# A change to a kernel

A Trainium2 kernel in Tile. Each change is traced through the code before it is run; then its result is given, and at the end why.

## The inputs

From the reference program:

~~~python
D_MODEL = 1024
BATCH = 1
SEQ = 256
DEPTH = 1
DEC_BATCH = 1
DEC_SEQ = 2048
PAST_LEN = 128
D_MIX = D_MODEL
HEAD_DIM = 64
N_Q_HEADS = (D_MIX // 2) // HEAD_DIM
N_KV_HEADS = 2
Q_PER_KV = N_Q_HEADS // N_KV_HEADS
D_ATTN = N_Q_HEADS * HEAD_DIM
D_KV = N_KV_HEADS * HEAD_DIM
D_LRU = D_MIX - D_ATTN
N_LRU_BLOCKS = 8
LRU_BLOCK = D_LRU // N_LRU_BLOCKS
LRU_C = 8.0
CONV_W = 4
CONV_PAD = (2, 1)
D_IN = D_ATTN + 2 * D_KV + 2 * D_LRU
D_FF = 4 * D_MODEL
GRID_W = 64
ROPE_HALF = HEAD_DIM // 2
ROPE_THETA = 10000.0
Q_BLOCK = 128
EPS = 1e-6
kernel_name = "hymba_rglru_axial_gqa_encoder"
_drawn_inputs = setup_inputs
def setup_inputs(seed: int = 0) -> dict:
    key = jax.random.key(seed)
    ks = jax.random.split(key, 20)
    f32 = jnp.float32
    def nrm(k, shape, scale):
        return jax.random.normal(k, shape, f32) * scale
    a0 = jax.random.uniform(ks[12], (DEPTH, 2, D_LRU), f32, minval=0.9, maxval=0.999)
    return {
        "x_prompt": nrm(ks[0], (BATCH, SEQ, D_MODEL), 1.0),
        "x_sample": nrm(ks[1], (DEC_BATCH, DEC_SEQ, D_MODEL), 1.0),
        "norm_mix_g": 1.0 + nrm(ks[2], (DEPTH, D_MODEL), 0.02),
        "w_in": nrm(ks[3], (DEPTH, D_MODEL, D_IN), D_MODEL ** -0.5),
        "q_norm_g": 1.0 + nrm(ks[4], (DEPTH, HEAD_DIM), 0.02),
        "k_norm_g": 1.0 + nrm(ks[5], (DEPTH, HEAD_DIM), 0.02),
        "conv_w": nrm(ks[6], (DEPTH, CONV_W, D_LRU), CONV_W ** -0.5),
        "conv_b": nrm(ks[7], (DEPTH, D_LRU), 0.01),
        "lru_wa": nrm(ks[8], (DEPTH, 2, N_LRU_BLOCKS, LRU_BLOCK, LRU_BLOCK), LRU_BLOCK ** -0.5),
        "lru_ba": nrm(ks[9], (DEPTH, 2, D_LRU), 0.01),
        "lru_wx": nrm(ks[10], (DEPTH, 2, N_LRU_BLOCKS, LRU_BLOCK, LRU_BLOCK), LRU_BLOCK ** -0.5),
        "lru_bx": nrm(ks[11], (DEPTH, 2, D_LRU), 0.01),
        "lru_lambda": jnp.log(a0) - jnp.log1p(-a0),
        "w_out": nrm(ks[13], (DEPTH, D_MIX, D_MODEL), D_MIX ** -0.5),
        "norm_mlp_g": 1.0 + nrm(ks[14], (DEPTH, D_MODEL), 0.02),
        "w_up": nrm(ks[15], (DEPTH, D_MODEL, D_FF), D_MODEL ** -0.5),
        "w_down": nrm(ks[16], (DEPTH, D_FF, D_MODEL), D_FF ** -0.5),
        "norm_final_g": 1.0 + nrm(ks[17], (D_MODEL,), 0.02),
    }
def setup_inputs(seed=0):
    import zlib
    import numpy as np
    out = dict(_drawn_inputs(seed))
    spreads = {}
    factors = {'norm_mix_g': 4.647,
     'q_norm_g': 8.0,
     'k_norm_g': 8.0,
     'lru_ba': 36.691,
     'lru_bx': 33.948,
     'norm_mlp_g': 10.885,
     'norm_final_g': 8.213,
     'conv_b': 6.241}
    for name, (base, spread) in spreads.items():
        noise = np.random.default_rng([zlib.crc32(name.encode()), seed]).standard_normal(out[name].shape)
        drawn = base * np.exp(spread * noise) if base else spread * noise
        out[name] = __import__('jax').numpy.asarray(drawn.astype(out[name].dtype))
    for name, factor in factors.items():
        out[name] = (out[name] * factor).astype(out[name].dtype)
    return out
~~~

## The kernel

This version passes the check below. Parts that the changes do not touch are left out, as marked.

~~~python
import itertools
import math
from contextlib import ExitStack
import numpy as np
import concourse.bass as bass
import concourse.tile as tile
from concourse import mybir
from concourse._compat import with_exitstack
from concourse.masks import make_identity
F32 = mybir.dt.float32
FR = mybir.dt.float32r
AF = mybir.ActivationFunctionType
ALU = mybir.AluOpType
AX = mybir.AxisListType
PSUM = bass.MemoryType.PSUM
P = 128
D = 1024
KC = D // P
SEQ = 256
DEC = 2048
T = SEQ + DEC
NT = 512
EPS = 1e-6
NFF = 32
G = 4
NG = NFF // G
RAW_AT = 13
EVERY = 5
LRU_EVERY = 1
EVAC = 300
REST_PACE = 8
ORDER_S = [0, 6, 1, 10, 7, 2, 11, 8, 3, 12, 9, 13, 4, 5]
ORDER_T = [6, 4, 5, 7, 0, 1, 8, 2, 3, 9, 10, 11, 12, 13]
AHEAD = [4, 3, 3]
WBUFS = [3, 3, 3]
POOL_SUB = 3
PA_AT = 2
PA_END = 12
SWAP16 = [(i + 16) % 32 for i in range(32)]
V_GMIX, V_GMLP, V_GFIN = 0, 8, 16
V_QG, V_QGS, V_KG, V_KGS = 24, 25, 26, 27
V_CW, V_CB = 28, 44
V_BA, V_BX, V_LAM = 48, 56, 64
NV = 72
def f32(ap):
    return ap.bitcast(F32)
class Ticks:
    def __init__(self):
        self.active = []
    def spawn(self, g):
        self.active.append(g)
        return g
    def tick(self):
        for g in list(self.active):
            if next(g, self) is self:
                self.active.remove(g)
    def drain(self):
        while self.active:
            self.tick()
@with_exitstack
def trunk(ctx, tc, xT, w_in, w_out, w_up, w_down, vecs, wa, wx, cos, sin, outT):
# ... lines 62 to 67 left out
    gtt = nc.gpsimd.tensor_tensor
    scan = nc.vector.tensor_tensor_scan
    load = nc.sync.dma_start
    store = nc.sync.dma_start
    def loadr(out, src):
        load(f32(out), src)
    ticks = Ticks()
    tick, spawn = ticks.tick, ticks.spawn
    const = ctx.enter_context(tc.tile_pool(name="const", bufs=1))
    dram = ctx.enter_context(tc.tile_pool(name="dram", bufs=1, space=bass.MemoryType.DRAM))
    def dtile(shape, name):
        return dram.tile(shape, F32, name=name, tag=name)
    def ctile(shape, name, dt=F32):
        return const.tile(shape, dt, name=name, tag=name)
    vec = ctile([P, NV], "vec")
    load(vec, vecs)
    def vcol(i):
        return vec[:, i:i + 1]
# ... lines 86 to 91 left out
    segs = [("p", 0, SEQ)] + [(f"s{i}", SEQ + NT * i, NT) for i in range(4)]
# ... lines 93 to 96 left out
    r_d = {r: dtile([4, 2, P, n], f"r_d{r}") for r, n in (("p", SEQ), ("s", DEC))}
    gel_d = {r: dtile([4, P, n], f"gel_d{r}") for r, n in (("p", SEQ), ("s", DEC))}
    sp_d = [[dtile([P, DEC], f"sp{i}_d{c}") for i in range(3)] for c in range(4)]
    hb_d = [dtile([P, DEC], f"hb_d{c}") for c in range(4)]
    x2_d = {r: dtile([8, P, n], f"x2_d{r}") for r, _, n in segs}
    class WStream:
        def __init__(self, pool, srcs, saved, ahead, bufs, copy, sub):
            self.pool, self.srcs, self.ahead, self.copy, self.sub = pool, srcs, ahead, copy, sub
            self.saved = saved
            self.bufs = dict(zip(("wf", "wh", "wl"), bufs))
            self.at = [0, 0, 0]
            self.f, self.h, self.l = {}, {}, {}
            self.kept = {}
        def _tile(self, tag, dt, i):
            return self.pool.tile([P, 512], dt, tag=tag, name=f"{tag}_{i}", bufs=self.bufs[tag])
        def load(self, end):
            while self.at[0] < end:
                i = self.at[0]
                hi, _, first = self.saved[i]
                if first or hi is None:
                    self.f[i] = self._tile("wf", F32, i)
                    load(self.f[i], self.srcs[i])
                self.at[0] += 1
        def advance(self, now):
            self.load(min(now + self.ahead[0], len(self.srcs)))
            for st, a in list(enumerate(self.ahead))[1:]:
                while self.at[st] < min(now + a, len(self.srcs)):
                    i = self.at[st]
                    if i in self.kept:
                        tile_ = self.kept[i][st - 1]
                    else:
                        tile_ = self._tile(("wh", "wl")[st - 1], FR, i)
                    hi, lo, first = self.saved[i]
                    if st == 1:
                        self.h[i] = tile_
                        if i in self.f:
                            self.copy(i)(tile_, self.f[i])
                            if first and hi is not None:
                                store(hi, f32(tile_))
                        else:
                            loadr(tile_, hi)
                    else:
                        self.l[i] = tile_
                        f = self.f.pop(i, None)
                        if first:
                            self.sub(i)(tile_, f, f32(self.h[i]), op=ALU.subtract)
                            store(lo, f32(tile_))
                        else:
                            loadr(tile_, lo)
                    self.at[st] += 1
        def __getitem__(self, ik):
            i, k = ik
            s = slice(P * k, P * k + P)
            return self.h[i][:, s], self.l[i][:, s]
    def faster(g, every):
        for i, _ in enumerate(g):
            if i % (every + 1) != every:
                yield
    def evac(dst, src, r):
        with tc.high_priority(offset=EVAC):
            tt(dst, src, r, op=ALU.mult)
    def halves(src):
        return [src[:, 0:512], src[:, 512:1024]]
    def mm3(ps, wh, wl, xh, xl, first, last):
        mm(ps, wh, xh, start=first, stop=False)
        mm(ps, wh, xl, start=False, stop=False)
        mm(ps, wl, xh, start=False, stop=last)
    def rsqrt_newton(ps, r, w, mul):
        act(r, ps, AF.Abs_reciprocal_sqrt, bias=eps)
        mul(w, r, r, op=ALU.mult)
        stt(out=w, in0=ps, scalar=EPS, in1=w, op0=ALU.add, op1=ALU.mult)
        stt(out=r, in0=w, scalar=3.0, in1=r, op0=ALU.subtract, op1=ALU.mult)
    order_s, order_t = ORDER_S, ORDER_T
    keys = [("i", m, e) for m in order_s + order_t for e in range(2)]
    n1 = len(keys)
    for _ in segs:
        for m in range(0, KC, 2):
            keys += [("o", m + e, b) for b in range(2) for e in range(2)]
        keys += [(step, e) for step in up_down() for e in range(2)]
    srcs, saved, scratch = [], [], {}
    for key in keys:
# ... lines 178 to 184 left out
        srcs.append(halves(w)[e])
        first = key not in scratch
        if first:
            scratch[key] = [dtile([P, 512], f"w{t}_d{len(scratch)}") if t == "l" or key[0] == "i" else None
                            for t in ("h", "l")]
        saved.append((*scratch[key], first))
    nb = (len(srcs) - n1) // len(segs)
    wp = ctx.enter_context(tc.tile_pool(name="w", bufs=1))
    ws = WStream(wp, srcs, saved, AHEAD, WBUFS, lambda i: nc.vector.tensor_copy if i < 6 else nc.scalar.copy,
                 lambda i: gtt if n1 <= i < n1 + nb and i % POOL_SUB else tt)
    ps_m = ctx.enter_context(tc.tile_pool(name="psm", bufs=1, space=PSUM))
    banks = [itertools.cycle(("m0", "m1", "m2"))]
    def mm_tile(name):
        return ps_m.tile([P, NT], F32, tag=next(banks[0]), name=name)
# ... lines 199 to 207 left out
    def load_keys(r, k1, k2, o, n):
        for k, i in ((k1[0:64], 0), (k1[64:128], 1), (k2[0:64], 0)):
            loadr(k[:, :, o:o + n], k_d[r][i, :, o:o + n].rearrange("(a p) n -> p a n", a=2))
    def load_cat(r, t0, n, up):
        cat = []
        for i in range(4):
            c4 = up.tile([P, G, n], FR, tag=f"u{i % 2}", name=f"cat{i}")
            src = a_d[r][:, i] if i < 2 else r_d["p" if r == "p" else "s"][:, i - 2, :, t0:t0 + n]
            loadr(c4, src.rearrange("c p n -> p c n"))
            cat.append(c4)
        return cat
    with ExitStack() as c1:
        hp = c1.enter_context(tc.tile_pool(name="h1", bufs=2))
        cp = c1.enter_context(tc.tile_pool(name="c1", bufs=1))
        xs_ = right.enter_context(ExitStack())
        xp = xs_.enter_context(tc.tile_pool(name="x1", bufs=KC, side="right"))
        sb = c1.enter_context(tc.tile_pool(name="s1", bufs=1))
        sl = c1.enter_context(tc.tile_pool(name="sl1", bufs=2))
        lr = c1.enter_context(tc.tile_pool(name="lru", bufs=1))
        ps_a = c1.enter_context(tc.tile_pool(name="psa1", bufs=1, space=PSUM))
        ps_g = c1.enter_context(tc.tile_pool(name="psg1", bufs=3, space=PSUM))
        ones_h = cp.tile([P, P], F32, name="ones_h")
        nc.vector.memset(ones_h, 0.0)
        nc.vector.memset(ones_h[0:64, 0:64], 1.0 / 64)
        nc.vector.memset(ones_h[64:128, 64:128], 1.0 / 64)
        def load_x(t0, n, xs):
            for k in range(KC):
                load(xs[k], xT[k * P:(k + 1) * P, t0:t0 + n])
            return xs
        def x_tiles(tag):
            return [xp.tile([P, NT], F32, tag=tag, name="x") for _ in range(KC)]
        def split(xs, hh, hl):
            for k in range(KC):
                act(hh[k], xs[k], AF.Identity, scale=vcol(V_GMIX + k))
                stt(out=hl[k], in0=xs[k], scalar=vcol(V_GMIX + k), in1=f32(hh[k]), op0=ALU.mult, op1=ALU.subtract)
                if k % 2:
                    yield
        def squares(xs, n):
            acc = sb.tile([P, NT], F32, tag="acc", name="acc")
            for k in range(KC):
                if k == 0:
                    act(acc[:, :n], xs[k], AF.Square)
                else:
                    s = sb.tile([P, NT], F32, tag="b", name="sq", bufs=3)
                    act(s[:, :n], xs[k], AF.Square)
                    gtt(acc[:, :n], acc[:, :n], s[:, :n], op=ALU.add)
                if k % 2:
                    yield
            return acc
        def roots(acc, n, r):
            ps = ps_a.tile([P, 2, NT], F32, tag="st", name="ps_n")
            mm(ps[:, 0, :n], ones_d, acc[:, :n], start=True, stop=True)
            yield
            w = sb.tile([P, NT], F32, tag="b", name="w1", bufs=3)
            rsqrt_newton(ps[:, 0, :n], r, w[:, :n], tt)
            ts(r, r, -0.5, None, op0=ALU.mult)
            yield
        def r_tile():
            return sb.tile([P, NT], F32, tag="r1", name="r1", bufs=2)
        def h_tiles():
            hs = [hp.tile([P, KC, NT], FR, tag=t, name=t) for t in ("hh", "hl")]
            return [[h[:, k, :] for k in range(KC)] for h in hs]
        LW = 1026
        sets = []
        h_p = [[], []]
        for i in range(2):
            for _ in range(KC // 2):
                t = xp.tile([P, NT], FR, tag="xa", name="hp")
                h_p[i] += [t[:, :SEQ], t[:, SEQ:]]
        h_s, r_s = [], []
        r_p = sb.tile([P, SEQ], F32, tag="rp", name="rp")
        xs_p = []
        for _ in range(2):
            t = sb.tile([P, 1024], F32, tag="a", name="x_p", bufs=2)
# ... lines 282 to 287 left out
        for tag in ("xc", "af", "ab", "vf"):
            t = lr.tile([P, LW], F32, tag=tag, name="x1")
# ... lines 290 to 306 left out
        for _ in start():
            pass
        CUT = 1022
# ... lines 310 to 317 left out
        for _ in range(4):
# ... lines 319 to 338 left out
        g_d = [[dtile([P, 512], f"g{t}_d{c}") for t in "hl"] for c in range(4)]
        gate_split = set()
        def load_gates(c):
            if c in gate_split:
                parts = [cp.tile([P, 2, 2, P], FR, tag=t, name=t, bufs=2) for t in ("wgh", "wgl")]
# ... lines 344 to 347 left out
            wgf = sl.tile([P, 512], F32, tag="gz", name="wgf", bufs=2).rearrange("p (g d n) -> p g d n", g=2, d=2)
# ... lines 349 to 353 left out
            wgh = cp.tile([P, 2, 2, P], FR, tag="wgh", name="wgh", bufs=2)
            act(wgh, wgf, AF.Copy)
            wgl = cp.tile([P, 2, 2, P], FR, tag="wgl", name="wgl", bufs=2)
# ... lines 357 to 360 left out
        def project(i, h, n):
            ps = mm_tile("ps_in")
            for k in range(KC):
                mm3(ps[:, :n], *ws[2 * i + k // 4, k % 4], h[0][k], h[1][k], k == 0, k == KC - 1)
                if k == 3:
                    tick()
            tick()
            return ps
        def do_gelu(dst, n, ps, r):
            y = sl.tile([P, NT], F32, tag="gy", name="gy", bufs=2)
            z = sl.tile([P, NT], F32, tag="gz", name="gz", bufs=2)
            evac(y[:, :n], ps[:, :n], r)
            act(z[:, :n], y[:, :n], AF.Square, scale=math.sqrt(0.044715))
            yield
            stt(out=z[:, :n], in0=z[:, :n], scalar=1.0, in1=y[:, :n], op0=ALU.add, op1=ALU.mult)
            yield
            act(z[:, :n], z[:, :n], AF.Tanh, scale=math.sqrt(2.0 / math.pi))
            yield
            stt(out=z[:, :n], in0=z[:, :n], scalar=1.0, in1=y[:, :n], op0=ALU.add, op1=ALU.mult)
            store(dst, z[:, :n])
        def do_qk(qs, g, m, pos, outs):
            ps = ps_a.tile([P, 2, NT], F32, tag="st", name="ps_q")
            w = qs[0].shape[1]
            pf = ps.rearrange("p a n -> p (a n)")[:, :w * len(qs)]
            for i, qq in enumerate(qs):
                s = sb.tile([P, NT], F32, tag="b", name="qs", bufs=3)
# ... lines 387 to 389 left out
            r = sb.tile([P, 1024], F32, tag="r", name="rq")
            act(r[:, :w * len(qs)], pf, AF.Abs_reciprocal_sqrt, bias=eps)
            for i, qq in enumerate(qs):
                sw = sb.tile([P, NT], F32, tag="b", name="qsw", bufs=3)
                nc.vector.stream_shuffle(sw[:, :w], qq, SWAP16)
                p0, pw = pos + (w * i if m > SEQ else 0), min(m, w)
                ct = sb.tile([P, NT], F32, tag="ct", name="ct")
                sn = sb.tile([P, NT], F32, tag="sn", name="sn")
# ... lines 398 to 404 left out
                t = sb.tile([P, NT], F32, tag="b", name="wq", bufs=3)
# ... lines 406 to 411 left out
                for o, ww, dh, dl in outs[i]:
                    qh = sl.tile([P, NT], FR, tag="xh", name="qh", bufs=2)
                    act(qh[:, :ww], qq[:, o:o + ww], AF.Copy)
                    ql = sl.tile([P, NT], FR, tag="xl", name="ql", bufs=2)
# ... lines 416 to 419 left out
        def do_v(r, t0, n, ps, root):
            v = sl.tile([P, NT], F32, tag="gy", name="v", bufs=2)
            evac(v[:, :n], ps[:, :n], root)
            yield
            pt = ps_g.tile([P, NT], F32, tag="g", name="pt")
# ... lines 425 to 428 left out
            for o in range(0, n // P, 2):
                vt = sl.tile([P, NT], FR, tag="xh", name="vt", bufs=2)
# ... lines 431 to 438 left out
        def lru_gates(gates, xb, xc, gt, o, m, c):
# ... lines 440 to 443 left out
            xh = sl.tile([P, NT], FR, tag="xh", name="xh", bufs=2)
            act(xh[:, :m], xc[:, o:o + m], AF.Copy)
            xl = sl.tile([P, NT], FR, tag="xl", name="xl", bufs=2)
            gtt(xl[:, :m], xc[:, o:o + m], f32(xh[:, :m]), op=ALU.subtract)
            yield
            for d in range(2):
                for g in range(2):
                    ps = ps_g.tile([P, NT], F32, tag="g", name="ps_g")
                    mm3(ps[:, :m], gates[0][:, g, d, :], gates[1][:, g, d, :], xh[:, :m], xl[:, :m], True, True)
                    gi = 8 * g + 4 * d + c
                    act(gt[g][d][:, o:o + m], ps[:, :m], AF.Tanh, scale=0.5, bias=hba[:, gi:gi + 1])
# ... lines 455 to 457 left out
        def lru(pieces, groups, w, done, gen):
            xc, af, ab, vf, vb = [lr.tile([P, LW], F32, tag=t, name=t) for t in ("xc", "af", "ab", "vf", "vb")]
            s2 = lr.tile([P, 2, LW], F32, tag="s2", name="s2")
            sf, sb_ = s2[:, 0, :], s2[:, 1, :]
            left = {}
            for (xb, o, m, c) in pieces:
                if c not in gate_w:
                    while any(g in ticks.active for g in left.get(c - 2, ())):
                        yield
                    gate_w[c] = load_gates(c)
                g = lru_gates(gate_w[c], xb, xc, [[af, ab], [vf, vb]], o, m, c)
                next(g)
                convs[gen] -= 1
                left.setdefault(c, []).append(spawn(g))
                yield
            while any(g in ticks.active for l in left.values() for g in l):
                yield
            for (a, s, v, d) in ((af, sf, vf, 0), (ab, sb_, vb, 1)):
# ... lines 476 to 482 left out
            for (a, s, v) in ((af, sf, vf), (ab, sb_, vb)):
                stt(out=s[:, :w], in0=a[:, :w], scalar=1.0, in1=s[:, :w], op0=ALU.add, op1=ALU.mult)
                gtt(s[:, :w], s[:, :w], v[:, :w], op=ALU.mult)
            yield
            for (o, m, c, carry) in groups:
                scan(sf[:, o:o + m], af[:, o:o + m], sf[:, o:o + m], 0.0 if carry is None else carry,
                     op0=ALU.mult, op1=ALU.add)
            done += [ab, sb_, sf]
        def lru_prompt(xb):
            done = []
            gate_w.clear()
            yield from lru([(xb[c], SEQ * c, SEQ, c) for c in range(4)],
                           [(SEQ * c, SEQ, c, None) for c in range(4)], 4 * SEQ, done, 0)
            while len(gelus["p"]) < 4 or any(g in ticks.active for g in gelus["p"]):
                yield
            for c in range(4):
                ge = sb.tile([P, NT], F32, tag="b", name="ge", bufs=3)
                load(ge[:, :SEQ], gel_d["p"][c])
                lru_out(sl, r_d["p"][c], ge[:, :SEQ], *[t[:, SEQ * c:SEQ * c + SEQ] for t in done], 0.0)
                yield
        def lru_sample(c, xb, hf, gen):
            gate_w.pop(c, None)
            mine = cuts[2:] if hf else cuts[:2]
            t0 = mine[0][0]
            n = sum(m for _, m in mine)
            done = []
            yield from lru([(xb[:, o - t0:], o - t0, m, c) for o, m in mine],
                           [(0, n, c, cfw[:, c:c + 1] if hf else None)], n, done, gen)
            if hf == 0:
                nc.vector.tensor_copy(cfw[:, c:c + 1], done[2][:, n - 1:n])
            for d, t in zip(sp_d[c], done):
                store(d[:, t0:t0 + n], t[:, :n])
        def lru_out(pool, dst, ge, ab, ub, hf, init):
            scan(ub[:, ::-1], ab[:, ::-1], ub[:, ::-1], init, op0=ALU.mult, op1=ALU.add)
            gated(pool, ("xh", "xl"), dst, ge, ub, hf)
        def gated(pool, tags, dst, ge, ub, hf):
            w = ge.shape[1]
            gtt(hf, hf, ub, op=ALU.add)
            stt(out=hf, in0=hf, scalar=0.5, in1=ge, op0=ALU.mult, op1=ALU.mult)
            rh = pool.tile([P, NT], FR, tag=tags[0], name="rh", bufs=2)
            act(rh[:, :w], hf, AF.Copy)
            rl = pool.tile([P, NT], FR, tag=tags[1], name="rl", bufs=2)
            tt(rl[:, :w], hf, f32(rh[:, :w]), op=ALU.subtract)
            store(dst[0], f32(rh[:, :w]))
            store(dst[1], f32(rl[:, :w]))
        def attention_p(heads):
            def xa(name, dt=FR):
                return xp.tile([P, NT], dt, tag="xa", name=name)
            k1, k2, vv = [xp.tile([P, NT], FR, tag="xb", name=t) for t in ("k1p", "k2p", "vvp")]
# ... lines 532 to 534 left out
            nc.gpsimd.memset(f32(k2[64:65]), 1.0)
            loadr(vv, v_d["p"])
            yield
            for j in heads:
                o_sb = xp.tile([P, NT], F32, tag="xb", name="osbp")
                accs = []
                for kv in range(2):
                    rows = slice(64 * kv, 64 * kv + 64)
                    other = slice(64 - 64 * kv, 128 - 64 * kv)
                    qd, ql = xa("qdp"), xa("qlp")[0:65]
                    for t, i in ((qd[0:64], 0), (qd[64:128], 0), (ql[0:64], 1)):
                        loadr(t.rearrange("p (j n) -> p j n", j=2), q_d["p"][j:j + 2, i, rows, :].rearrange("j p n -> p j n"))
                    yield
                    mx = sb.tile([P, 4], F32, tag="mxp", name="mxp", bufs=2)
                    for i in range(0, 4, 2):
                        s = ps_m.tile([P, NT], F32, tag="m2", name="s_mxp")
                        for e in range(2):
                            mm(s[:, e * SEQ:(e + 1) * SEQ], qd[:, (i + e) * P:(i + e + 1) * P], k1[:, kv, :],
                               start=True, stop=True)
                        nc.vector.tensor_reduce(mx[:, i:i + 2], s.rearrange("p (e n) -> p e n", e=2), axis=AX.X, op=ALU.max)
                    yield
                    pm = ps_m.tile([P, NT], F32, tag="m2", name="pmp")
# ... lines 557 to 561 left out
                    for c in range(2):
                        ks = slice(c * P, (c + 1) * P)
                        s = ps_m.tile([P, NT], F32, tag="m2", name="s_tp")
                        mm(s, k1[:, kv, ks], qd, start=True, stop=False)
                        mm(s, k2[0:65, kv, ks], ql, start=False, stop=True)
                        pf = xa("pfp", F32)
                        act(pf, s, AF.Exp)
                        ph = xa("php")
                        act(ph, pf, AF.Copy)
                        pl = xa("plp")
                        tt(pl, pf, f32(ph), op=ALU.subtract)
                        pfs.append(pf)
                        parts += [(c, ph), (c, pl)]
                    gtt(pfs[1], pfs[0], pfs[1], op=ALU.add)
                    yield
                    po = ps_m.tile([P, NT], F32, tag="m2", name="pop")
# ... lines 578 to 582 left out
                    ah, al = [xp.tile([P, NT], FR, tag="xb", name=t) for t in ("ahp", "alp")]
# ... lines 584 to 587 left out
                pden = ps_m.tile([P, NT], F32, tag="m2", name="pdenp")
# ... lines 589 to 599 left out
        XW = 1036
# ... lines 601 to 605 left out
        def lru_worker():
            while queue or not closed:
                if queue:
                    yield from queue.pop(0)
                yield
        spawn(lru_worker())
        def enter(xs, t):
            while not sets:
                yield
            sets.pop(0)
            h = h_tiles()
            yield from split(xs, *h)
            h_s.append(h)
            acc = yield from squares(xs, NT)
            r = r_tile()
            yield from roots(acc, NT, r)
            r_s.append(r)
        entering = []
        def enter_all():
            while len(h_s) < 4:
                while not entering:
                    yield
                xs, t = entering.pop(0)
                yield from enter(xs, t)
# ... lines 630 to 632 left out
        for hf in range(2):
# ... lines 634 to 636 left out
            for ii, m in enumerate((order_s, order_t)[hf]):
# ... lines 638 to 647 left out
                if hf == 1 and ii == PA_END:
# ... lines 649 to 652 left out
                    u_p2 = right.enter_context(tc.tile_pool(name="up2", bufs=2, side="right"))
                    h_p2 = right.enter_context(tc.tile_pool(name="hp2", bufs=1, side="right"))
                    cat = load_cat("p", 0, SEQ, u_p2)
                if 6 <= m < 10:
# ... lines 657 to 660 left out
                    xb = lr.tile([P, XW], F32, tag="xb", name="xb", bufs=2)
# ... lines 662 to 668 left out
                if m <= 4:
                    qs = sb.tile([P, 1024], F32, tag="a", name="qk", bufs=2)
                for r, t, t0 in tiles:
                    if t is None:
                        ps = project(i, h_p, SEQ)
                        root = r_p
                        if 6 <= m < 10:
                            x = xp.tile([P, NT], F32, tag="xb", name="xb_p")
# ... lines 677 to 687 left out
                        elif m == 4:
                            k = xp.tile([P, NT], F32, tag="xb", name="k_p")[:, :SEQ]
                            evac(k, ps[:, :SEQ], root)
                            qk_p.append(spawn(do_qk([k], qkg[:, 2:4], SEQ, 0, [[(0, SEQ, k_d["p"][0], k_d["p"][1])]])))
                        else:
                            if m % 2 == 0:
                                q_p.append(xp.tile([P, NT], F32, tag="xb", name="q_p"))
# ... lines 695 to 736 left out
    with ExitStack() as c2:
        banks[0] = itertools.cycle(("m0", "m1"))
        sm = c2.enter_context(tc.tile_pool(name="m2", bufs=1))
        kvp = c2.enter_context(tc.tile_pool(name="kv", bufs=1))
        qp = c2.enter_context(tc.tile_pool(name="q2", bufs=2))
        pp = c2.enter_context(tc.tile_pool(name="p2", bufs=3))
        sb = c2.enter_context(tc.tile_pool(name="s2", bufs=2))
        ps_s = c2.enter_context(tc.tile_pool(name="pss", bufs=2, space=PSUM))
        ps_x = c2.enter_context(tc.tile_pool(name="psx", bufs=1, space=PSUM))
        kv_s = [kvp.tile([P, 2, DEC], FR, tag="k1", name="k1"), kvp.tile([65, 2, DEC], FR, tag="k2", name="k2"),
                kvp.tile([P, DEC // P, 320], FR, tag="vv", name="vv2")]
        nc.gpsimd.memset(f32(kv_s[1][64:65]), 1.0)
        nc.gpsimd.memset(f32(kv_s[2][:, :, 128:192]), 1.0)
        def load_kv():
            for o in range(0, DEC, NT):
                load_keys("s", *kv_s[:2], o, NT)
                yield
            for o in range(0, DEC // P, 4):
                for kv in range(2):
                    loadr(kv_s[2][:, o:o + 4, 192 * kv:192 * kv + P], v_d["s"][:, o:o + 4, kv])
                yield
        units = []
        for r, _, _ in segs[1:]:
# ... lines 760 to 764 left out
        def qview(ap, nj):
            return ap.rearrange("p (j n) -> p j n", j=nj) if nj > 1 else ap
        def load_q(u):
            _, _, _, q, _, nj = units[u]
            qd = qp.tile([P, NT], FR, tag="qd", name="qd", bufs=3)
            loadr(qview(qd[0:64], nj), q[0])
            loadr(qview(qd[64:128], nj), q[0])
            return qd
        def load_ql(u):
            _, _, _, q, _, nj = units[u]
            ql = qp.tile([65, NT], FR, tag="ql", name="ql2")
            loadr(qview(ql[0:64], nj), q[1])
            return ql
        qt = {}
        def guard(u):
# ... lines 780 to 787 left out
            mx = sb.tile([P, 4, 4], F32, tag="mx", name="mx", bufs=2)
            for b in range(nb):
                for i in range(4):
                    s = ps_x.tile([P, NT], F32, tag="aux", name="s_mx", bufs=2)
# ... lines 792 to 795 left out
            if nb > 1:
                m4 = sb.tile([P, 4], F32, tag="m4", name="m4", bufs=2)
                nc.vector.tensor_reduce(m4, mx[:, :, :nb], axis=AX.X, op=ALU.max)
            yield
            pm = ps_x.tile([P, NT], F32, tag="aux", name="pm", bufs=2)
# ... lines 801 to 803 left out
        def finish(u, accs, o_sb, sd):
            _, _, _, _, out, nj = units[u]
            pden = ps_x.tile([P, NT], F32, tag="aux", name="pden", bufs=2)
            for i, (hv, a) in enumerate(accs):
                mm(pden, hv, a, start=i == 0, stop=i == 3)
            rc = sb.tile([P, NT], F32, tag="sh", name="rc", bufs=1)
# ... lines 810 to 816 left out
            oh = sb.tile([P, NT], FR, tag="dh", name="oh", bufs=2)
            act(oh, o_sb, AF.Copy)
            ol = sb.tile([P, NT], FR, tag="dl", name="ol", bufs=2)
# ... lines 820 to 823 left out
        finished = []
        finals = []
        pair = []
        def combine(u, po, pq, acc):
# ... lines 828 to 830 left out
            if kv == 0:
                pair[:] = [sb.tile([P, NT], F32, tag="osb", name="osb", bufs=1),
                           sb.tile([P, NT], F32, tag="sd", name="sd", bufs=1), []]
            o_sb, sd, accs = pair
            sh = sb.tile([P, NT], F32, tag="sh", name="sh", bufs=1)
# ... lines 836 to 840 left out
            ah = sb.tile([P, NT], FR, tag="dh", name="dh", bufs=2)
            act(ah, acc, AF.Copy)
            al = sb.tile([P, NT], FR, tag="dl", name="dl", bufs=2)
# ... lines 844 to 848 left out
        LAG = 3
        def attention():
# ... lines 851 to 854 left out
            for u, (kvt, nk, kv, _, _, _) in enumerate(units):
                nkc = nk // P
                k1, k2, vv = kvt
                qd, ql = qt.pop(u)
                g = guard(u + 1) if u + 1 < len(units) else iter(())
                acc = sb.tile([P, NT], F32, tag="acc2", name="acc2", bufs=2)
                po = ps_x.tile([P, NT], F32, tag="o", name="po")
                pq = ps_m.tile([P, NT], F32, tag="m2", name="pq")
                tail.append(values(u, po, pq, acc, vv, kv, nkc, qd, ql, k1, k2))
                i = 0
                while i < nkc or g is not None:
                    i += 1
                    if g is not None and next(g, tail) is tail:
                        g = None
                    for v in list(tail):
                        if next(v, tail) is tail:
                            tail.remove(v)
                    yield
            while tail:
                for v in list(tail):
                    if next(v, tail) is tail:
                        tail.remove(v)
                yield
        def values(u, po, pq, acc, vv, kv, nkc, qd, ql, k1, k2):
            p = {}
            whole, part = 192 * kv, 64 + 64 * kv
            for c in range(nkc + LAG):
                if c < nkc:
                    ks = slice(c * P, (c + 1) * P)
                    s = ps_s.tile([P, NT], F32, tag="s", name="s_t")
                    mm(s, k1[:, kv, ks], qd, start=True, stop=False)
                    mm(s, k2[:, kv, ks], ql, start=False, stop=True)
                if c >= LAG:
                    i = c - LAG
                    ph, pl = p.pop(i)
                    mm(po, vv[:, i, whole:whole + P], ph, start=i == 0, stop=i == nkc - 1)
                    mm(pq, vv[:, i, part:part + P], pl, start=i == 0, stop=i == nkc - 1)
                if c < nkc:
                    act(s, s, AF.Exp)
                    ph = pp.tile([P, NT], FR, tag="ph", name="ph", bufs=LAG + 1)
                    act(ph, s, AF.Copy)
                    pl = pp.tile([P, NT], FR, tag="pl", name="pl", bufs=LAG)
                    tt(pl, s, f32(ph), op=ALU.subtract)
                    if c == 1:
                        gtt(acc, f32(p[0][0]), f32(ph), op=ALU.add)
                    elif c > 1:
                        gtt(acc, acc, f32(ph), op=ALU.add)
                    p[c] = (ph, pl)
                yield
            yield from combine(u, po, pq, acc)
        def mean_sq(acc, n):
            ps = ps_x.tile([P, NT], F32, tag="aux", name="ps_st", bufs=2)
            mm(ps[:, :n], ones_d, acc[:, :n], start=True, stop=True)
            return ps
        def sum_sq(acc, m, src, n):
            if m == 0:
                act(acc[:, :n], src, AF.Square)
            else:
                s = sm.tile([P, NT], F32, tag="ev", name="sq", bufs=2)
                act(s[:, :n], src, AF.Square)
                gtt(acc[:, :n], acc[:, :n], s[:, :n], op=ALU.add)
        at = itertools.count(n1)
        def out_evac(r, m, t0, n, ps, hh, hl, acc):
            x = sm.tile([P, NT], F32, tag="xr", name="xr", bufs=2)
            load(x[:, :n], xT[m * P:(m + 1) * P, t0:t0 + n])
            tt(x[:, :n], x[:, :n], ps[:, :n], op=ALU.add)
            act(hh[:, m, :n], x[:, :n], AF.Identity, scale=vcol(V_GMLP + m))
            stt(out=hl[:, m, :n], in0=x[:, :n], scalar=vcol(V_GMLP + m), in1=f32(hh[:, m, :n]),
                op0=ALU.mult, op1=ALU.subtract)
            store(x2_d[r][m], x[:, :n])
            sum_sq(acc, m, x[:, :n], n)
            if m == KC - 1:
                yield
                ps = mean_sq(acc, n)
                yield
                r2 = acc
                ts(r2[:, :n], ps[:, :n], EPS, None, op0=ALU.add)
                for o in range(0, n, P):
                    nc.vector.reciprocal(r2[:, o:o + P], r2[:, o:o + P])
                    yield
        def up_evac(ps, n, uh, ul, f):
            e = sm.tile([P, NT], F32, tag="ev", name="rl2", bufs=2)
            act(e[:, :n], ps[:, :n], AF.Relu)
            act(uh[:, f, :n], e[:, :n], AF.Square)
            gtt(e[:, :n], e[:, :n], e[:, :n], op=ALU.mult)
            yield
            tt(ul[:, f, :n], e[:, :n], f32(uh[:, f, :n]), op=ALU.subtract)
        def final(r, t0, n, ys, r2):
            acc = sm.tile([P, NT], F32, tag="accf", name="accf", bufs=1)
            for m in range(KC):
                y = ys[m]
                x = sm.tile([P, NT], F32, tag="xr", name="x2r", bufs=2)
                load(x[:, :n], x2_d[r][m])
                gtt(y[:, :n], y[:, :n], r2[:, :n], op=ALU.mult)
                gtt(y[:, :n], y[:, :n], x[:, :n], op=ALU.add)
                yield
                sum_sq(acc, m, y[:, :n], n)
            yield
            ps = mean_sq(acc, n)
            yield
            rr = sm.tile([P, NT], F32, tag="accf", name="r3", bufs=1)
            w = sm.tile([P, NT], F32, tag="ev", name="w3", bufs=2)
            rsqrt_newton(ps[:, :n], rr[:, :n], w[:, :n], tt)
            yield
            for m in range(KC):
                y = ys[m]
                stt(out=y[:, :n], in0=y[:, :n], scalar=gfin[:, m:m + 1], in1=rr[:, :n], op0=ALU.mult, op1=ALU.mult)
                store(outT[m * P:(m + 1) * P, t0:t0 + n], y[:, :n])
                if m % 2:
                    yield
        def last_prepare(r, n, y, m, r2):
            x = sm.tile([P, NT], F32, tag="xr", name="x2r", bufs=2)
            load(x[:, :n], x2_d[r][m])
            gtt(y[:, :n], y[:, :n], r2[:, :n], op=ALU.mult)
            yield
            gtt(y[:, :n], y[:, :n], x[:, :n], op=ALU.add)
        def last_add(y, s, m, ps, r2, sq):
            z = sm.tile([P, NT], F32, tag="ev", name="zl", bufs=2)[:, s]
# ... lines 973 to 978 left out
            if 0 < m < KC - 2:
                gtt(sq[:, s], sq[:, s], z, op=ALU.add)
            if m == KC - 2:
                act(cbuf, y[:, 0:1], AF.Abs_reciprocal_sqrt)
            nc.scalar.mul(y[:, s], y[:, s], gfin[:, m:m + 1])
            return z
        def last_end(t0, s, ys, sums):
            yield
            ps = ps_x.tile([P, NT], F32, tag="aux", name="ps_f", bufs=2)[:, s]
            for i, t in enumerate(sums):
                mm(ps, ones_d, t, start=i == 0, stop=i == 2)
            yield
            rr = sm.tile([P, NT], F32, tag="xr", name="rl", bufs=2)[:, s]
            w = sm.tile([P, NT], F32, tag="xr", name="wl", bufs=2)[:, s]
            rsqrt_newton(ps, rr, w, tt)
            yield
            for m in range(KC):
                (gtt if m % 3 == 2 else tt)(ys[m][:, s], ys[m][:, s], rr, op=ALU.mult)
                store(outT[m * P:(m + 1) * P, t0 + s.start:t0 + s.stop], ys[m][:, s])
                if m % 2:
                    yield
        def mlp(r, t0, n, hp, up, yp, cat, last=False):
            hh = hp.tile([P, KC, n], FR, tag="hh", name="h2h")
            hl = hp.tile([P, KC, n], FR, tag="hl", name="h2l")
            acc = sm.tile([P, NT], F32, tag="r2", name="accm", bufs=1)
            for m in range(0, KC, 2):
                pss = [mm_tile("ps_o") for _ in range(2)]
                for b in range(2):
                    for e in range(2):
                        i = next(at)
                        ws.advance(i)
                        for k in range(4):
                            mm3(pss[e][:, :n], *ws[i, k], cat[2 * b][:, k, :n], cat[2 * b + 1][:, k, :n],
                                b == 0 and k == 0, b == 1 and k == 3)
                        tick()
                        if b == 1:
                            spawn(out_evac(r, m + e, t0, n, pss[e], hh, hl, acc))
            ys = [yp.tile([P, n], F32, tag="y", name=f"y{m}") for m in range(KC)]
            us = {}
            for kind, g, f in up_down():
                if kind == "u":
                    if f == 0:
                        us[g] = (up.tile([P, G, n], FR, tag="u0", name="uh"), up.tile([P, G, n], FR, tag="u1", name="ul"))
                    ps = mm_tile("ps_u")
                    for b in range(2):
                        i = next(at)
                        ws.advance(i)
                        for k in range(4):
                            mm3(ps[:, :n], *ws[i, k], hh[:, 4 * b + k, :n], hl[:, 4 * b + k, :n],
                                b + k == 0, b == 1 and k == 3)
                        tick()
                    spawn(up_evac(ps, n, *us[g], f))
                elif not (last and g == NG - 1):
                    uh, ul = us[g]
                    for e in range(2):
                        i = next(at)
                        ws.advance(i)
                        ps = mm_tile("ps_d")
                        for k in range(G):
                            mm3(ps[:, :n], *ws[i, k], uh[:, k, :n], ul[:, k, :n], k == 0, k == G - 1)
                        tick()
                        y = ys[2 * f + e]
                        if g == 0:
                            act(y[:, :n], ps[:, :n], AF.Copy)
                        else:
                            tt(y[:, :n], y[:, :n], ps[:, :n], op=ALU.add)
                            if last and g == NG - 2:
                                spawn(last_prepare(r, n, y, 2 * f + e, acc))
            if last:
                uh, ul = us[NG - 1]
                for o in range(0, n, n // 2):
                    s = slice(o, o + n // 2)
                    sq = sm.tile([P, NT], F32, tag="accf", name="sql", bufs=1)
                    sums = []
                    for m in range(KC):
                        i = len(srcs) - KC + m
                        ws.advance(i)
                        ps = mm_tile("ps_d")[:, s]
                        for k in range(G):
                            mm3(ps, *ws[i, k], uh[:, k, s], ul[:, k, s], k == 0, k == G - 1)
                        tick()
                        sums.append(last_add(ys[m], s, m, ps, acc, sq))
                    spawn(last_end(t0, s, ys, [sq[:, s]] + sums[-2:]))
            else:
                finals.append(spawn(final(r, t0, n, ys, acc)))
        def lru_back(ob):
            for c in range(4):
                init = 0.0
                for i in reversed(range(4)):
                    s = slice(NT * i, NT * i + NT)
                    ts_ = [ob.tile([P, NT], F32, tag=t, name=t, bufs=2) for t in ("ab", "ub", "hf", "ge")[:4 if i == 0 else 2]]
                    for d, t in zip(sp_d[c] + [gel_d["s"][c]], ts_):
                        load(t, d[:, s])
                    ab, ub = ts_[:2]
                    yield
                    if i:
                        scan(ub[:, ::-1], ab[:, ::-1], ub[:, ::-1], init, op0=ALU.mult, op1=ALU.add)
                        store(hb_d[c][:, s], ub)
                    else:
                        lru_out(ob, r_d["s"][c, :, :, s], ts_[3], ab, ub, ts_[2], init)
                    init = ub[:, 0:1]
                    yield
        def lru_rest():
            for i in range(1, 4):
                for c in range(4):
                    s = slice(NT * i, NT * i + NT)
                    ub, hf = [sm.tile([P, NT], F32, tag="xr", name=t, bufs=2) for t in ("ubr", "hfr")]
                    ge = sm.tile([P, NT], F32, tag="ev", name="ger", bufs=2)
                    for t, d in ((ub, hb_d[c]), (hf, sp_d[c][2]), (ge, gel_d["s"][c])):
                        load(t, d[:, s])
                    yield
                    gated(sb, ("dh", "dl"), r_d["s"][c, :, :, s], ge, ub, hf)
                    for _ in range(REST_PACE):
                        yield
        for m in range(KC):
            ws.kept[len(srcs) - KC + m] = [t.rearrange("p a n -> p (a n)")[:, NT * m:NT * m + NT] for t in kv_s[::2]]
        spawn(load_kv())
        spawn(faster(attention(), EVERY))
        with ExitStack() as c3:
            back = spawn(lru_back(c3.enter_context(tc.tile_pool(name="back", bufs=2))))
            mlp(*segs[0], h_p2, u_p2, c3.enter_context(tc.tile_pool(name="yp2", bufs=8)), cat)
            while back in ticks.active or any(g in ticks.active for g in finals):
                tick()
        right.close()
        hp = c2.enter_context(tc.tile_pool(name="h2", bufs=1))
        yp = c2.enter_context(tc.tile_pool(name="y2", bufs=8))
        up = c2.enter_context(tc.tile_pool(name="u2", bufs=2))
        for b, (r, t0, n) in list(enumerate(segs))[1:]:
            while 8 * b - 1 not in finished:
                tick()
            cat = load_cat(r, t0 - SEQ, n, up)
            if b == 1:
                spawn(lru_rest())
            mlp(r, t0, n, hp, up, yp, cat, b == len(segs) - 1)
        ticks.drain()
def up_down():
    seq = []
    for g in range(NG):
        seq += [("u", g, f) for f in range(1 if g else 0, G)]
        down = [("d", g, m) for m in range(KC // 2)]
        if g + 1 < NG:
            seq.append(("u", g + 1, 0))
        if g + 2 == NG:
            held = down.pop()
        if g + 1 == NG:
            seq.append(held)
        seq += down
    return seq
def _constants():
    pos = np.arange(DEC)
# ... lines 1129 to 1133 left out
    for p in range(P):
# ... lines 1135 to 1137 left out
        sin[p] = np.sin(ang) * (-1.0 if d % 32 < 16 else 1.0)
    return cos, sin
def _layout(i):
    a = {k: np.asarray(v) for k, v in i.items()}
# ... lines 1142 to 1144 left out
    perm = np.concatenate(qcols + [np.arange(512, D + 768)])
    out = {"xT": x.T}
    out["w_in"] = w[:, perm].reshape(KC, P, 14, P).transpose(2, 1, 0, 3).reshape(14, P, D)
    rperm = np.concatenate(qcols + [np.arange(512, D)])
# ... lines 1149 to 1152 left out
    qg = np.tile(a["q_norm_g"][0], 2)
    kg = np.tile(a["k_norm_g"][0], 2)
# ... lines 1155 to 1163 left out
    out["cos"], out["sin"] = _constants()
    return {k: np.ascontiguousarray(v) for k, v in out.items()}
_INS = ["xT", "w_in", "w_out", "w_up", "w_down", "vecs", "wa", "wx", "cos", "sin"]
def kernel(**inputs):
# ... lines 1168 to 1172 left out
    for name in _INS:
        arrays[f"in_{name}_dram"] = lay[name]
        args.append(nc.dram_tensor(f"in_{name}_dram", lay[name].shape, mybir.dt.from_np(lay[name].dtype),
                                   kind="ExternalInput").ap())
    args.append(nc.dram_tensor("out_0_dram", (D, T), F32, kind="ExternalOutput").ap())
# ... lines 1178 to 1183 left out
~~~

## The check

Each version is built for the chip and then run in the instruction-level simulator with its race detector on. The run must end, and the outputs must be finite and agree with the reference within bounds. A version can fail by a data race, a semaphore race, a deadlock, NaN or inf, wrong values, a read of memory that it has not written, or a refusal by the build. The simulator fills memory that was never written with NaN and refuses most reads of bytes that still belong to an earlier tile. Tile gives a tile its slot at its first write; tiles of one tag take their slots in the order in which the code first writes them, while other ready work may be reordered; a deadlock over slots is found when the kernel is built.

## Change 1, to the kernel above

~~~diff
--- before.py
+++ after.py
@@ -208,14 +208,14 @@
     def load_keys(r, k1, k2, o, n):
         for k, i in ((k1[0:64], 0), (k1[64:128], 1), (k2[0:64], 0)):
             loadr(k[:, :, o:o + n], k_d[r][i, :, o:o + n].rearrange("(a p) n -> p a n", a=2))
-    def load_cat(r, t0, n, up):
+    def load_cat(r, t0, n, up, late=()):
         cat = []
-        for i in range(4):
+        for i in range(4 - len(late)):
             c4 = up.tile([P, G, n], FR, tag=f"u{i % 2}", name=f"cat{i}")
             src = a_d[r][:, i] if i < 2 else r_d["p" if r == "p" else "s"][:, i - 2, :, t0:t0 + n]
             loadr(c4, src.rearrange("c p n -> p c n"))
-            cat.append(c4)
-        return cat
+            cat.append([c4[:, k, :] for k in range(G)])
+        return cat + list(late)
     with ExitStack() as c1:
         hp = c1.enter_context(tc.tile_pool(name="h1", bufs=2))
         cp = c1.enter_context(tc.tile_pool(name="c1", bufs=1))
@@ -914,9 +914,7 @@
                 act(s[:, :n], src, AF.Square)
                 gtt(acc[:, :n], acc[:, :n], s[:, :n], op=ALU.add)
         at = itertools.count(n1)
-        def out_evac(r, m, t0, n, ps, hh, hl, acc):
-            x = sm.tile([P, NT], F32, tag="xr", name="xr", bufs=2)
-            load(x[:, :n], xT[m * P:(m + 1) * P, t0:t0 + n])
+        def out_evac(r, m, t0, n, ps, hh, hl, acc, x):
             tt(x[:, :n], x[:, :n], ps[:, :n], op=ALU.add)
             act(hh[:, m, :n], x[:, :n], AF.Identity, scale=vcol(V_GMLP + m))
             stt(out=hl[:, m, :n], in0=x[:, :n], scalar=vcol(V_GMLP + m), in1=f32(hh[:, m, :n]),
@@ -1003,16 +1001,21 @@
             acc = sm.tile([P, NT], F32, tag="r2", name="accm", bufs=1)
             for m in range(0, KC, 2):
                 pss = [mm_tile("ps_o") for _ in range(2)]
+                xs = [sm.tile([P, NT], F32, tag="xr", name="xr", bufs=2) for _ in range(2)]
+                for e in range(2):
+                    load(xs[e][:, :n], xT[(m + e) * P:(m + e + 1) * P, t0:t0 + n])
                 for b in range(2):
                     for e in range(2):
                         i = next(at)
                         ws.advance(i)
                         for k in range(4):
-                            mm3(pss[e][:, :n], *ws[i, k], cat[2 * b][:, k, :n], cat[2 * b + 1][:, k, :n],
+                            mm3(pss[e][:, :n], *ws[i, k], cat[2 * b][k], cat[2 * b + 1][k],
                                 b == 0 and k == 0, b == 1 and k == 3)
                         tick()
                         if b == 1:
-                            spawn(out_evac(r, m + e, t0, n, pss[e], hh, hl, acc))
+                            g = out_evac(r, m + e, t0, n, pss[e], hh, hl, acc, xs[e])
+                            if next(g, g) is not g:
+                                spawn(g)
             ys = [yp.tile([P, n], F32, tag="y", name=f"y{m}") for m in range(KC)]
             us = {}
             for kind, g, f in up_down():
@@ -1061,6 +1064,17 @@
                     spawn(last_end(t0, s, ys, [sq[:, s]] + sums[-2:]))
             else:
                 finals.append(spawn(final(r, t0, n, ys, acc)))
+        late = []
+        def early(r, t0, n):
+            while len(finished) < len(units) // 2:
+                yield
+            tiles = [pp.tile([P, NT], FR, tag="ph", name="cath", bufs=LAG + 1) for _ in range(G)]
+            tiles += [pp.tile([P, NT], FR, tag="pl", name="catl", bufs=LAG) for _ in range(LAG)]
+            tiles += [qp.tile([P, NT], FR, tag="qd", name="catl", bufs=3)]
+            for i in range(2):
+                for k in range(G):
+                    loadr(tiles[G * i + k], r_d["s"][k, i, :, t0 - SEQ:t0 - SEQ + n])
+            late.extend((tiles[:G], tiles[G:]))
         def lru_back(ob):
             for c in range(4):
                 init = 0.0
@@ -1106,7 +1120,9 @@
         for b, (r, t0, n) in list(enumerate(segs))[1:]:
             while 8 * b - 1 not in finished:
                 tick()
-            cat = load_cat(r, t0 - SEQ, n, up)
+            cat = load_cat(r, t0 - SEQ, n, up, late)
+            if b == len(segs) - 2:
+                spawn(early(*segs[-1]))
             if b == 1:
                 spawn(lru_rest())
             mlp(r, t0, n, hp, up, yp, cat, b == len(segs) - 1)
~~~

### Trace

1. The hunks in order.
 - `load_cat`: new argument `late`, loads `4 - len(late)` tiles (tags u0/u1), and returns lists of `[P, n]` slices.
 - `out_evac`: its own `xr` tile and load are gone; `x` is passed in.
 - `mlp`: per pair of `m`, two `xr` tiles (pool sm, bufs=2) are made and loaded before the pair's matmuls. `cat[..][k]` replaces `cat[..][:, k, :n]`. `out_evac` now runs its first step at once through `next(g, g)`.
 - `early`: after `len(units) // 2` entries in `finished`, takes 4 `ph`, 3 `pl` and 1 `qd` tile and loads `r_d["s"]` for the last segment into them.
 - Main loop: passes `late`, and spawns `early` at b == 3.

2. Indexing of `cat`. For i < 2 the slices are `[P, 256]` or `[P, 512]`, equal to n in each mlp. The late lists hold `r_d["s"][k, 0]` as high parts and `r_d["s"][k, 1]` as low parts, in positions 2 and 3. The old loop loaded `[:, i - 2]` there, so the meaning is the same. `range(4 - 2)` loads the two attention parts only. Indexing closes.

3. Generator handling. `next(g, g) is not g` spawns only if the generator yielded. For m < 7 it runs to its end in one step; for m == 7 the first yield returns None, so it is spawned for the tail. Order is kept: `r2 = acc` is produced in later ticks. Closed.

4. Does `early` take attention's slots too soon? `finish` sums four accumulators (`stop=i == 3`) and `combine` opens a pair at `kv == 0`, which suggests one finish per two units: 32 units, 16 finishes. The line that appends to `finished` is left out. With one entry per pair, `early` starts only after the last pair, and no later `ph`, `pl` or `qd` tile is asked for. This part rests partly on an unseen line and is not used for the verdict.

5. Are the rows that `early` loads written? `lru_rest` starts at b == 1 and handles 12 pieces with about 9 ticks each, about 108 ticks. One mlp makes 16 + 64 + 64 = 144 ticks, so the stores are in the code before b == 3, and Tile orders DRAM tile accesses. Closed.

6. Tag `xr`, two slots, is the riskiest alteration: both slots are held across four ticks. Other users of `xr` inside ticks are `lru_rest` (`ubr`, `hfr`) and `final` (`x2r`). `out_evac` lets go of `x` only after `sum_sq`, which for m > 0 writes a new tile of tag `ev` (bufs=2).

7. First with `lru_rest`, b == 1. The finals of segment p were drained before. Order: xs0, xs1; then in a tick ubr, hfr, ger (`ev`). ger takes one `ev` slot and waits for hfr and ubr. `out_evac(0)` squares straight into `acc`; `out_evac(1)` uses the other `ev` slot and needs nothing of ger. Both xr slots are freed, and ubr and hfr proceed. For a later pair both squares pass one after the other through the same free slot. No cycle here.

8. Now `final`. At the end of mlp(b=1) it is spawned after the last tick. Does the loop `while 8 * b - 1 not in finished: tick()` run it out before mlp(b=2)? Attention makes 6 steps per 5 ticks. Mlp(p) plus mlp(s0) give at least 288 ticks, about 345 steps. Units 0 to 15 at 16 steps each need 256, and about 290 if guard takes 18 steps. So unit 15 is probably already finished, and the loop makes no tick. The same holds at b=3 and b=4, with still more slack. `final` then runs during the out-projection ticks of the next mlp.

9. Ticks of mlp(b=2), numbering from 1. In tick j `final` does `sum_sq(j-2)`, then loads x2r(j-1). Pair 0 has ticks 1 to 4, pair 1 ticks 5 to 8.
 Order on `xr`: xs0, xs1, x2r0, x2r1, x2r2, x2r3, xs2, xs3, x2r4, x2r5, ...
 Order on `ev`, with f for final and o for out_evac: f1, f2, o1, then f3 (tick 5), f4 (tick 6), f5 (tick 7), o2, f6 (tick 8), o3.

10. Pair 0. x2r0 needs xs0 or xs1 freed. `out_evac(0)` writes `acc` (tag r2, bufs=1), whose old tile is read by `gtt(y, y, r2)` of all eight m. Those products need no x2r, so they can run ahead. xs0 is freed; x2r0 to x2r3 pass through that slot one by one; f1 and f2 follow; o1 frees xs1. Pair 0 gets through.

11. Pair 1. xs2 and xs3 now take both slots. x2r4 comes next and waits for xs2 or xs3. xs2 is freed only after `act(s[:, :n], src, AF.Square)` of `out_evac(2)`, which is the first write of o2. xs3 likewise needs o3, later in the order. Tiles of one tag are first written in code order, so o2 must follow f4. f4 is `sum_sq(4)` of `final`, which reads y4 after `gtt(y[:, :n], y[:, :n], x[:, :n], op=ALU.add)`, which reads x2r4.
 Chain: x2r4 → xs2 → o2 → f4 → y4 → x2r4. It is closed on itself.

12. Could a spare `ev` slot break it? No: the order of first writes holds o2 behind f4 whatever slots are free. Could x2r4 go ahead of xs2? No: both are of tag `xr`, and xs2 is loaded first in code. Could a different tick offset help? Only if `final` had about eight ticks before the pair loop, which step 8 makes unlikely at b=2, b=3 and b=4 alike.

13. Did the old text have this chain? There the `xr` load and the square into `ev` were in the same step of `out_evac`, so no `x2r` load or `final` square fell between them. The removed lines in `out_evac` were what kept its `xr` load and its square in the same step.

14. New operands: `load` into F32 SBUF tiles, and `loadr` through `f32(...)`, so no cast; matmul reads FR tiles. Legal. Pools sm, pp and qp gain no tags or bufs, so space does not grow.

15. Weighing: indexing, data and operand legality close; step 4 leans on an unseen line, and its bad case would also be a wait over slots. The cycle of step 11 follows from printed lines and the tick count. Expected: the scheduler cannot place x2r4 of the first sample segment's `final`, and the build reports a deadlock over slots.

Verdict before the run: it deadlocks (chance of passing: 8 in 100).

### Result

The version deadlocked.

~~~text
DeadlockException: Deadlock detected!
Tile x2r_16937 (needed by I-16938, InstDMACopy from kernel.py::945) is waiting for a slot of tag 'xr' of pool 'm2' (bufs=2); all of that tag's slots are held by xr_16898, xr_16899.
Tile qd_17850 (needed by I-17851, InstDMACopy from kernel.py::73) is waiting for a slot of tag 'qd' (without tag= or offset=, a tile's tag is its name) of pool 'q2' (bufs=3); all of that tag's slots are held by qd_15999, qd_16572, qd_17225.
Tile ql2_17853 (needed by I-17854, InstDMACopy from kernel.py::73) is waiting for a slot of tag 'ql' of pool 'q2' (bufs=2); all of that tag's slots are held by ql2_16575, ql2_17228.
Tile wh_359_17302 (needed by I-17303, InstTensorCopy from kernel.py::133) is waiting for a slot of tag 'wh' of pool 'w' (bufs=3); all of that tag's slots are held by wh_356_17163, wh_357_17198, wh_358_17263.
Tile wl_359_17304 (needed by I-17305, InstDMACopy from kernel.py::73) is waiting for a slot of tag 'wl' of pool 'w' (bufs=3); all of that tag's slots are held by wl_356_17165, wl_357_17200, wl_358_17265.
Tile ps_o_17255 (needed by I-17267, InstMatmult from kernel.py::161) is waiting for a slot of tag 'm0' of pool 'psm' (bufs=1); all of that tag's slots are held by ps_o_17086.
Tile wf_362_17388 (needed by I-17389, InstDMACopy from kernel.py::118) is waiting for a slot of tag 'wf' of pool 'w' (bufs=3); all of that tag's slots are held by wf_359_17261, wf_360_17300, wf_361_17338.
Tile ps_o_17256 (needed by I-17306, InstMatmult from kernel.py::161) is waiting for a slot of tag 'm1' of pool 'psm' (bufs=1); all of that tag's slots are held by ps_o_17087.
Tile s_t_17325 (needed by I-17326, InstMatmult from kernel.py::885) is waiting for a slot of tag 's' of pool 'pss' (bufs=2); all of that tag's slots are held by s_t_17236, s_t_17287.
If the tiles on a line above must be live at the same time, raise bufs= for their tag or give some of them another tag.
[cut]
~~~

## Trying a fix

Step 11 found it: `x2r_16937` waits for `xr_16898` and `xr_16899`, pair 1's tiles; `wh_356` belongs to pair 3, blocked behind. A repair must free `xs` without a new `ev` tile. Squaring into `x` after its store does so and needs no space; a third tag adds 4 KiB per partition.

~~~diff
--- before.py
+++ after.py
@@ -921,5 +921,8 @@
                 op0=ALU.mult, op1=ALU.subtract)
             store(x2_d[r][m], x[:, :n])
-            sum_sq(acc, m, x[:, :n], n)
+            sq = acc if m == 0 else x
+            act(sq[:, :n], x[:, :n], AF.Square)
+            if m:
+                gtt(acc[:, :n], acc[:, :n], x[:, :n], op=ALU.add)
             if m == KC - 1:
                 yield
~~~

`out_evac` then needs only its matmul bank, its `x` and `acc`, whose old readers `gtt(y, y, r2)` need no `x2r`. So `xs2` is freed before any square of `final`, and `ev` no longer ties the orders. The square overwrites `x` only after the store and the other readers, which Tile orders. Values and space stay as they were. The remaining risk is `early`: its count rests on an unseen append to `finished`, and that path was never reached. Chance of passing: 82 in 100.

The patched version passed the check.

The run confirms that the patch clears the build's deadlock and gives right values; it was not run on a chip. It cures the fault and keeps the preload and `early`; the sum of squares now waits for the store. Three statements of the try are false. "must free `xs` without a new `ev` tile": a tag of its own for `xs` would open the ring as well, since `x2r4` would then not wait for `xs2`. "needs only": `out_evac` also writes `hh` and `hl`, which wait for their old readers. "before any square of `final`": the squares of y0 to y3 do not wait for `xs2`, and nothing holds them back until it is freed. No other printed place needs mending.

## Why change 1 failed

The deciding rule is in the statement of the check: tiles of one tag are first written in code order, whichever slots are free. A ring closes over two tags when a tile waits for held slots of the first tag, their release needs a first write in the second tag, and that write must follow one which needs the waiting tile. Orders that merely differ do no harm, as step 7 shows for `lru_rest`. Before the change, `out_evac` loaded its `xr` tile and squared it into `ev` within one step, so no tile of `final` could fall between the two.

On a chip. The build stops while the instructions are being ordered, so no program exists and nothing reaches a chip.

The trace in hindsight. Step 11 decided it, with the right pair and segment; step 9's two tag orders recount correctly.

Step 12 is false where it says: "Only if `final` had about eight ticks before the pair loop". Four would do: one `x2r` is loaded per tick, there are eight, and step 10 shows that the first pair's four ticks pass safely. Step 6 is false in "both slots are held across four ticks": `out_evac` of a pair's first tile runs right after the third tick, so in the code only the second tile is held across four, as step 9's list has it. Step 6's list of the other users of `xr` is also incomplete: `last_prepare` and `last_end` take it in ticks too, but only after the last segment's pairs, so the verdict is not touched.

Step 11 names only the square of y4 before the second pair's first square; y5's also comes before it, by step 9's own list.

The first result bears out steps 7 and 10: the first sample segment and the first pair of the next one got through. It also bears out step 8's guess, made over the left-out `guard` and `units`, that `final` was still running at b=2. It does not settle step 4's doubt about `finished`, since `early` is spawned only at b=3. The patched version keeps `early` as it is and passes, so its slots close no ring there.

To carry over. When a tile's load is hoisted so that it holds its slots across ticks, write out the first-write order of its tag and of every tag its release needs, with the generators that tick in between. Look for a tile that waits on the held slots and feeds a first write that stands, in the second order, before the one that the release needs.
